# A change to a kernel

A Trainium2 kernel in raw Bass. Each change is traced through the code before it is run; then its result is given, and at the end why.

## The inputs

From the reference program:

~~~python
D_MODEL = 1024
BATCH = 1
SEQ = 1024
DEPTH = 4
DEC_BATCH = 1
DEC_SEQ = 32
PAST_LEN = 512
CHUNK = 64
N_MIXERS = 3
Q_BLOCK = 128
EPS = 1e-6
NEG = -1e30
MIX_W = D_MODEL
MEM_TOKENS = 256
MEM_HEADS = 4
MEM_HEAD_DIM = 64
MEM_W = MEM_HEADS * MEM_HEAD_DIM
BRANCH_W = MIX_W - MEM_W
GATE_W = MIX_W
A_HEADS = 12
A_HEAD_DIM = 64
A_BAND_CHUNKS = 8
A_PAST_ROWS = A_BAND_CHUNKS * CHUNK
A_REL_CLIP = 128
B_HEADS = 6
B_HEAD_DIM = 64
B_V_DIM = 2 * B_HEAD_DIM
C_HEADS = 12
C_NOPE = 64
C_ROPE = 32
C_V = 64
C_Q_LORA = 384
C_KV_LORA = 256
ROPE_BASE = 10000.0
N_A = (DEPTH + 2) // 3
N_B = (DEPTH + 1) // 3
N_C = DEPTH // 3
IN_A = 3 * A_HEADS * A_HEAD_DIM + MEM_W + GATE_W
IN_B = 2 * B_HEADS * 2 * B_HEAD_DIM + B_HEADS * B_V_DIM + MEM_W + GATE_W
IN_C = C_Q_LORA + C_KV_LORA + C_ROPE + MEM_W + GATE_W
kernel_name = "hybrid_chunk_stream_encoder_step"
~~~

The reference program's inputs, by name, type and shape:

~~~text
x_prompt: float32 [1, 1024, 1024]
x_sample: float32 [1, 32, 1024]
cache_a_k: float32 [2, 1, 512, 12, 64]
cache_a_v: float32 [2, 1, 512, 12, 64]
cache_b_k: float32 [1, 1, 512, 6, 2, 64]
cache_b_v: float32 [1, 1, 512, 6, 128]
cache_c_lat: float32 [1, 1, 512, 256]
cache_c_rope: float32 [1, 1, 512, 32]
cache_mem_k: float32 [4, 1, 256, 4, 64]
cache_mem_v: float32 [4, 1, 256, 4, 64]
mem_prompt: float32 [1, 256, 1024]
norm_g: float32 [4, 1024]
final_g: float32 [1024]
mem_norm_g: float32 [4, 1024]
w_mem_kv: float32 [4, 1024, 512]
w_out: float32 [4, 1024, 1024]
w_in_a: float32 [2, 1024, 3584]
rel_bias_a: float32 [2, 257, 12]
w_in_b: float32 [1, 1024, 3584]
lambda_b: float32 [1, 4, 64]
subln_g_b: float32 [1, 128]
w_in_c: float32 [1, 1024, 1952]
q_norm_g_c: float32 [1, 384]
kv_norm_g_c: float32 [1, 256]
w_uq_c: float32 [1, 384, 1152]
w_ukv_c: float32 [1, 256, 1536]
~~~

## The kernel

This version passes the check below. Parts that the changes do not touch are left out, as marked.

~~~python
import math
from contextlib import ExitStack
import numpy as np
import concourse.bass as bass
from concourse import mybir
F32 = mybir.dt.float32
F32R = mybir.dt.float32r
ALU = mybir.AluOpType
ACT = mybir.ActivationFunctionType
D = 1024
KT = D // 128
SEQ, DEC, PAST = 1024, 32, 512
TOK = SEQ + DEC
KEYS = TOK + PAST
MEMT = 256
CHUNK_TOK = TOK // 3
CHUNK_KEY = KEYS // 4
DEPTH, CHUNK = 4, 64
BAND = 640
EPS = 1e-6
NEG = -1e30
Q_LORA, KV_LORA, ROPE = 384, 256, 32
# ... lines 23 to 28 left out
G_NORM, G_FINAL, G_MEM, G_SUB, G_Q, G_KV = 0, 32, 40, 72, 73, 76
N_GAINS = 78
PROB = 4928
# ... lines 32 to 34 left out
        self.width = segs[-1][1] + segs[-1][2]
# ... lines 36 to 40 left out
        self.job, self.g, self.tiles, self.chunks = job, g, tiles, chunks
# ... lines 42 to 46 left out
        self.n, self.kind, self.layer, self.index, self.tile = n, kind, layer, index, tile
# ... lines 48 to 51 left out
        self.n, self.weight, self.k_tiles, self.what = n, weight, k_tiles, what
        self.a, self.cols, self.dst, self.job = a, cols, dst, job
        self.chunk, self.chunks, self.bank = chunk, chunks, bank
        self.before = None
# ... lines 56 to 60 left out
    tiles, spans = [], []
# ... lines 62 to 102 left out
        for at in sorted(x[5] for x in cells):
# ... lines 104 to 109 left out
def decoded_unit(job):
    kind = job.kind
    if kind == "M":
        segs, keys = [(MEMT, 0, MEMT)], [(2, 128), (3, 128)]
    else:
        segs, keys = [(TOK, 0, PAST), (SEQ, PAST, DEC)], [(8 + i, 128) for i in range(4)] + [(12, DEC)]
# ... lines 116 to 126 left out
    tiles = [Tile(SEQ, DEC, segs, 384 if kind == "B" else 0)]
# ... lines 128 to 131 left out
        tiles, spans = prompt_tiles(job.kind, g)
# ... lines 133 to 137 left out
THIRDS, QUARTERS, KEY_QUARTERS = (token_chunks(TOK, CHUNK_TOK), token_chunks(TOK, TOK // 4),
                                  token_chunks(KEYS, CHUNK_KEY))
OPERANDS = {
    "M": [("mq", KT, THIRDS)],
    "A": [("q", KT, THIRDS), ("k", KT, THIRDS), ("v", KT, THIRDS)],
    "C": [("uqe", 3, THIRDS), ("uqo", 3, QUARTERS), ("ck", 2, KEY_QUARTERS), ("cv", 2, KEY_QUARTERS)],
}
# ... lines 145 to 150 stand in the diff
OUT_EARLY = (6,)
class Plan:
    def __init__(self):
        self.order = []
# ... lines 155 to 161 left out
        self.stored = None
        self.last_job = {}
        self.last_side = {}
        self.sum_turns = {}
        self.gated = {}
    def phase(self, name, **more):
        more["before"] = dict(turns=self.n_turns, scores=self.n_scores, unit=self.unit_done,
                              side=self.sides[-1] if self.sides else None)
        self.order.append(("phase", self.n_phases, name, more))
        self.n_phases += 1
    def weight(self, source, index, k_tiles, late=False):
        n = len(self.weights)
        self.weights.append((source, index, k_tiles, late))
        return n
# ... lines 176 to 185 left out
        j.before = self.jobs[-1] if self.jobs else None
        j.stored_before = self.stored
        if kind in "AB":
# ... lines 189 to 204 left out
    def side(self, weight, k_tiles, what, a, cols, dst, job, chunk, chunks, bank):
        s = Side(len(self.sides), weight, k_tiles, what, a, cols, dst, job, chunk, chunks, bank)
        s.before, s.unit_before = self.bank_held[bank], self.unit_done
        self.bank_held[bank] = s
        self.sides.append(s)
        return s
# ... lines 211 to 217 stand in the diff
            s = self.side(job.operand_weights[what], kt, what, a, n, None, job, c, chunks, bank_of(len(out)))
            job.sides.setdefault(what, []).append(s)
            out.append(s)
        return out
    def part(self, s, part, parts):
        self.order.append(("part", s, part, parts))
        if part == parts - 1 and s.chunk == s.chunks - 1 and s.what != "mem":
            if s.what in ("k", "v"):
                self.order.append((s.what + "store", s.job))
            self.last_side[s.weight] = s
            self.used(s.weight)
    def scores(self, u, t):
        tile = u.tiles[t]
        n = self.n_scores
        self.n_scores += 1
        banks = (0, 1) if tile.width > 512 else (t % 2,)
# ... lines 234 to 236 left out
        tile.n, tile.after, tile.at = n, max(found) if found else None, 512 * banks[0]
# ... lines 238 to 260 left out
        order = self.order
        first = jobs[0]
# ... lines 263 to 273 left out
        if first.kind in "AB":
# ... lines 275 to 304 left out
        order = self.order
        job, n = u.job, len(u.chunks)
        at = job.units.index(u)
# ... lines 308 to 371 left out
def course():
    p = Plan()
    w8 = 16
    layers = []
    for layer, kind in enumerate(KINDS):
        x = dict(kind=kind)
        tiles = [p.weight("w8", w8 + i, KT) for i in (0, 1, 2, 3, 4, 5, 6, 8, 7, 9)]
# ... lines 379 to 388 stand in the diff
                          for i in range(6)]
            w8 += 18
        x["out"] = [p.weight("w8", w8 + i, KT, late=kind == "C" and i < 2) for i in range(KT)]
# ... lines 392 to 410 left out
    ph = p.n_phases - 1
# ... lines 412 to 417 left out
    for layer, x in enumerate(layers):
        kind = x["kind"]
        memory = [p.job("M", layer, j, 6 + j) for j in range(2)]
        mixers = [p.job(kind, layer, i, i) for i in range(6)]
# ... lines 422 to 442 left out
        if kind == "C":
# ... lines 444 to 460 stand in the diff
        if layer < DEPTH - 1:
            p.phase("memload", layer=layer + 1)
        p.phase("out", layer=layer, weights=x["out"])
# ... lines 464 to 486 left out
class Signal:
    def __init__(self, sem):
        self.sem, self.value, self.final, self.values = sem, 0, 0, {}
    def mark(self, *key, by=1):
        self.value += by
        self.values[key] = self.value
        return self.sem
    def upto(self, *key):
        return self.sem, self.values.get(key, 0) if not self.final else self.values[key]
    def all(self):
        return self.sem, self.final
# ... lines 498 to 502 left out
def encoder(nc, x_in, mem_in, w8, wc_q, wc_kv, gains_in, lambda_in, rel_in, kcache, vcache, lat_cache,
# ... lines 504 to 506 left out
    place = [-(-nc.sbuf_base // 64) * 64]
    def sbuf(name, free, dtype=F32, at=None):
        size = 4 * int(np.prod(free))
        where = place[0] if at is None else at
        if at is None:
            place[0] += -(-size // 32) * 32
        return nc.alloc_sbuf_tensor_at(name, [128, *free], dtype, offset=where)
# ... lines 514 to 517 left out
    w_raw = sbuf("w_raw", [2, KT * 128])
    w_hi = sbuf("w_hi", [2, KT * 128], F32R)
    w_lo = sbuf("w_lo", [2, KT * 128], F32R)
# ... lines 521 to 528 stand in the diff
    mem_kv = sbuf("mem_kv", [4, MEMT], F32, at=qkv_at + 32 * KT * 128)
    mem_rstd = sbuf("mem_rstd", [MEMT], F32, at=qkv_at + 32 * KT * 128 + 16 * MEMT)
# ... lines 531 to 536 stand in the diff
    prob = sbuf("prob", [PROB])
    qo_at = place[0]
    qo_sp = sbuf("q_odd_split", [2, TOK], F32R)
# ... lines 540 to 547 left out
    bias = sbuf("bias", [2 * BAND])
    ident = sbuf("ident", [128])
    ones = sbuf("ones", [128])
    gains = sbuf("gains", [N_GAINS])
# ... lines 552 to 557 left out
    neg_lam, eps_sb, sub_gain = small[:, 0:1], small[:, 1:2], small[:, 2:3]
    h_v = h_flat[:, :].rearrange("p (s k t) -> p s k t", s=2, k=KT)
    lat_v = h_flat[:, 0:4 * KEYS].rearrange("p (s k t) -> p s k t", s=2, k=2)
    cq_at = 4 * KEYS
    cq_v = h_flat[:, cq_at:cq_at + 6 * TOK].rearrange("p (s k t) -> p s k t", s=2, k=3)
# ... lines 563 to 568 stand in the diff
    vb_sp = v_flat[:, 0:2 * 13 * 128].rearrange("p (s b d) -> p s b d", s=2, b=13)
    cached_v = v_cache[:, :, :].rearrange("p b (l d) -> p b l d", l=2)
# ... lines 571 to 574 left out
    pairs = lambda x: x.rearrange("p (a b) -> p a b", a=2)
# ... lines 576 to 578 left out
    rstd = rstd_sb[:, :]
    s_ps = [ctx.enter_context(nc.psum_tensor(f"scores{i}", [128, 1024], F32)) for i in range(2)]
    t_ps = [ctx.enter_context(nc.psum_tensor(f"turned{i}", [128, 512], F32)) for i in range(2)]
    acc = [ctx.enter_context(nc.psum_tensor(f"acc{i}", [128, 512], F32)) for i in range(2)]
    pair_banks = [s_ps[i // 2][:, 512 * (i % 2):512 * (i % 2) + 512] for i in range(4)] + [t[:, :] for t in t_ps]
    signals = []
    def signal(name):
        signals.append(Signal(ctx.enter_context(nc.semaphore(name))))
        return signals[-1]
# ... lines 588 to 595 left out
    side_ready, side_read, side_turned = signal("side_ready"), signal("side_read"), signal("side_turned")
# ... lines 597 to 601 left out
    scores_ready, scores_biased = signal("scores_ready"), signal("scores_biased")
# ... lines 603 to 608 left out
    k_stored, v_stored = signal("k_stored"), signal("v_stored")
    b_squared, b_summed, b_logged, b_rooted = (signal(n) for n in ("b_squared", "b_summed", "b_logged", "b_rooted"))
    b_normed = signal("b_normed")
    squared, summed, logged, rooted = signal("squared"), signal("summed"), signal("logged"), signal("rooted")
    x_squared, x_summed = signal("x_squared"), signal("x_summed")
    out_sq_added = signal("out_sq_added")
    normed, normed_hi, normed_lo = signal("normed"), signal("normed_hi"), signal("normed_lo")
    h_lo = signal("h_lo")
    normed_stored = [signal(f"normed_stored{i}") for i in range(2)]
    y_hi, y_lo = signal("y_hi"), signal("y_lo")
    x_reloaded = [signal(f"x_reloaded{f}") for f in range(KT)]
    out_ready, out_added, x_stored = signal("out_ready"), signal("out_added"), signal("x_stored")
# ... lines 621 to 627 stand in the diff
    pair_weights = {w: (t[3]["layer"], i) for t in plan.order if t[0] == "phase" and t[2] == "pair"
                    for i, w in enumerate(t[3]["weights"])}
    def norm_plan(what, layer):
        if what == "mem":
            return [mem_x[:, k, :] for k in range(KT)], D, [(0, MEMT)], []
        if what == "h":
            return [], D, THIRDS, [(y_sb[:, k, :], G_NORM + 8 * layer + k, h_v[:, 0, k, :], h_v[:, 1, k, :], None)
                                   for k in range(KT)]
# ... lines 636 to 647 stand in the diff
        if job.kind == "M":
            return (slice(0, 256), slice(0, 2 * MEMT)) if part == 0 else (slice(256, TOK), None)
        return (slice(0, 512), slice(0, 512)) if part == 0 else (slice(512, TOK), slice(512, KEYS))
    def splits_of(job, part):
        if job.kind == "C":
            half, quarters = TOK // 2, slice(2 * part, 2 * part + 2)
# ... lines 654 to 676 left out
        at = 32 + 2 * (u.n % 4) + t
# ... lines 678 to 680 left out
    def sync_program(sp):
        sp.dma_start(mem_x[:, :, :], mem_in).then_inc(mem_loaded.mark(0, by=16), 16)
        for dst, src in ((ident[:, :], ident_in), (gains[:, :], gains_in), (slopes[:, :], slope_in),
                         (lam[:, :], lambda_in.partition_broadcast(128))):
            sp.dma_start(dst, src).then_inc(consts_loaded.mark("consts", by=16), 16)
        norm_key = None
        for item in plan.order:
# ... lines 688 to 697 left out
            elif name == "phase":
# ... lines 699 to 738 left out
                elif what == "key_rope":
                    sp.wait_ge(*rotated.upto("keys", 2))
                    sp.dma_start(rope_out, raw[1][64:96, 0:TOK]).then_inc(k_stored.mark("rope", by=16), 16)
                elif what == "out":
# ... lines 743 to 745 left out
                        sp.wait_ge(*x_stored.upto(layer - 1, KT - 1))
# ... lines 747 to 752 stand in the diff
                    sp.wait_ge(*operand_lo.upto(job.before.n, 1))
                if job.kind == "M":
                    at = 4 * job.layer + job.index
                    sp.dma_start(raw[1][:, 0:MEMT], memkv_out[:, at, :]).then_inc(kcache_loaded.mark(job.n, by=16), 16)
                    sp.dma_start(raw[1][:, MEMT:2 * MEMT], memk_cache[job.layer, job.index]).then_inc(
# ... lines 758 to 786 left out
            elif name == "kstore":
                job = item[1]
                dst, first = (k_a[job.layer // 3, job.index], PAST) if job.kind == "A" else (k_b[job.index], 0)
                sp.wait_ge(*side_read.upto(job.sides["k"][-1].n))
                sp.dma_start(dst, raw[1][:, first:TOK]).then_inc(k_stored.mark(job.n, by=16), 16)
            elif name == "vstore":
                job = item[1]
                dst, first = (v_a[job.layer // 3, job.index], PAST) if job.kind == "A" else (v_b[job.index], 0)
                sp.wait_ge(*side_read.upto(job.sides["v"][-1].n))
                sp.dma_start(dst, raw[0][:, first:TOK]).then_inc(v_stored.mark(job.n, by=16), 16)
            elif name == "square":
                _, layer, f = item
                if layer < DEPTH - 1:
                    sp.wait_ge(*out_added.upto(layer, f, 2))
                    sp.dma_start(x_scr[layer][:, f, :], y_sb[:, f, :]).then_inc(x_stored.mark(layer, f, by=16), 16)
# ... lines 802 to 807 stand in the diff
    def scalar_program(act):
# ... lines 809 to 815 stand in the diff
            if first and what in ("mq", "q", "k", "ck") and job.before is not None:
                act.wait_ge(*operand_lo.upto(job.before.n, 1))
            if first and what == "k" and job.stored_before is not None:
                act.wait_ge(*k_stored.upto(job.stored_before.n))
            if first and what == "v" and job.stored_before is not None:
# ... lines 821 to 827 stand in the diff
                act.activation(raw[1][0:64, cols], src[0:64, 0:s.cols], ACT.Copy)
                act.activation(ko_raw[0:64, s.chunk, :], src[64:128, 0:s.cols], ACT.Copy).then_inc(side_read.mark(s.n), 1)
                return
            func, scale = ACT.Copy, 1.0
            if what == "mem":
                dst = mem_kv[:, s.dst % 4, :]
# ... lines 834 to 840 stand in the diff
                dst = raw[1 if what == "k" else 0][:, cols]
            act.activation(dst, src[:, 0:s.cols], func, scale=scale).then_inc(side_read.mark(s.n), 1)
# ... lines 843 to 857 stand in the diff
            elif what == "h" and layer == 0:
                act.wait_ge(*x_summed.upto(KT - 1))
            else:
                act.wait_ge(*summed.upto("out", layer - 1))
            root = mem_rstd[:, :] if what == "mem" else rstd
            for c, (a, cols) in enumerate(chunks):
                act.activation(root[:, a:a + cols], pair_banks[c][:, 0:cols], ACT.Ln, scale=1.0 / width,
# ... lines 865 to 875 stand in the diff
                n = item[1]
                wide = 128 * plan.weights[n][2]
                act.wait_ge(*w_loaded[n % 2].upto(n))
                if n - 2 in plan.last_side and plan.last_side[n - 2].what in ("uqe", "uqo"):
                    act.wait_ge(*side_ready.upto(plan.last_side[n - 2].n))
# ... lines 881 to 885 left out
                act.activation(w_hi[:, n % 2, 0:wide], w_raw[:, n % 2, 0:wide], ACT.Copy).then_inc(whi_made.mark(n), 1)
            elif name == "phase":
                _, ph, what, more = item
# ... lines 889 to 897 stand in the diff
                        act.wait_ge(*x_stored.upto(layer - 1, KT - 1))
                    for i in range(6):
                        a, n = THIRDS[i % 3]
# ... lines 901 to 911 stand in the diff
                        if k == OUT_ORDER[-1]:
                            act.wait_ge(*o_read.upto(more["before"]["unit"].n))
                            if more["before"]["unit"].job.kind == "B":
                                act.wait_ge(*b_normed.upto(more["before"]["unit"].n))
# ... lines 916 to 921 stand in the diff
                if f >= 2:
                    act.wait_ge(*x_summed.upto(f - 2))
                act.activation(raw[f % 2][:, 0:TOK], y_sb[:, f, :], ACT.Square).then_inc(x_squared.mark(f), 1)
            elif name == "ysplit":
                _, layer, k = item
                act.wait_ge(*o_read.upto(plan.gated[layer, k].n))
# ... lines 928 to 960 left out
            elif name == "turn":
                _, u, c = item
                chunk = u.chunks[c]
                act.wait_ge(*turned.upto(chunk.a))
                if chunk.p >= 2:
                    act.wait_ge(*pv_done.upto(chunk.p - 2))
                for i, (rows, c0, n) in enumerate(chunk.rects):
                    ins = act.activation(pt[0:rows, chunk.p % 2, 0, c0:c0 + n], t_ps[chunk.a % 2][0:rows, c0:c0 + n], ACT.Copy)
                ins.then_inc(turned_hi.mark(chunk.a), 1)
# ... lines 970 to 975 stand in the diff
                    if job.before is not None:
                        act.wait_ge(*scores_ready.upto(job.before.units[-1].tiles[0].n))
                    if job.kind == "M":
                        act.wait_ge(*side_read.upto(job.sides["mq"][-1].n))
# ... lines 980 to 998 left out
            elif name == "N" and item[1].job.kind == "B":
# ... lines 1000 to 1002 left out
                act.activation(sum_square(u, t), stat[0:tile.rows, 8 + i:9 + i], ACT.Square,
                               scale=math.sqrt(128 * EPS)).then_inc(sums_squared.mark(tile.n), 1)
# ... lines 1005 to 1036 left out
    def vector_program(dve):
        dve.wait_ge(*consts_loaded.upto("consts"))
        dve.wait_ge(*ones_set.upto(0))
        for i in range(2):
            dve.tensor_tensor_reduce(out=prob[:, 4096 + 64 * i:4160 + 64 * i],
                                     in0=lam[:, 128 * i:128 * i + 64], in1=lam[:, 128 * i + 64:128 * i + 128],
                                     scale=1.0, scalar=0.0, op0=ALU.mult, op1=ALU.add,
# ... lines 1044 to 1049 left out
        norm_key = None
# ... lines 1051 to 1055 left out
        def rotate(key, x, dst, tmp):
            dve.tensor_tensor(tmp[64:96], x[96:128], rope_v[96:128], ALU.mult)
            dve.tensor_tensor(dst[64:96], x[64:96], rope_v[64:96], ALU.mult).then_inc(rotated.mark(*key, 1), 1)
            dve.wait_ge(*rotated.upto(*key, 1))
            dve.tensor_tensor(dst[64:96], dst[64:96], tmp[64:96], ALU.add).then_inc(rotated.mark(*key, 2), 1)
        for item in plan.order:
            name = item[0]
            if name == "phase":
                _, ph, what, more = item
                if what == "norm":
                    norm_key = ph
                    kind = more["what"]
                    _, _, _, steps = norm_plan(kind, more.get("layer", 0))
                    if steps:
                        dve.wait_ge(*rooted.upto(ph))
                    else:
                        mem_key = ph
                    for n, (tile, g, hi, lo, store) in enumerate(steps):
# ... lines 1074 to 1080 stand in the diff
                                                 op0=ALU.mult, op1=ALU.mult).then_inc(normed.mark(ph, n), 1)
                        if kind == "h":
                            for m in [n - 1] * (n > 0) + [n] * (n == len(steps) - 1):
                                dve.wait_ge(*normed_hi.upto(ph, m))
                                dve.tensor_tensor(steps[m][3], norm_slot(m)[0], steps[m][2].bitcast(F32),
                                                  ALU.subtract).then_inc(h_lo.mark(ph, m), 1)
                elif what == "latent_cache":
                    dve.wait_ge(*side_read.upto(more["before"]["side"].n))
# ... lines 1089 to 1111 stand in the diff
                        if k not in OUT_EARLY:
                            low_half_of_y(layer, k)
# ... lines 1114 to 1120 left out
            elif name == "part":
# ... lines 1122 to 1124 left out
                if s.what in ("uqe", "uqo") and part == parts - 1:
                    half, cols = TOK // 2, slice(s.a, s.a + s.cols)
                    if s.what == "uqe":
                        dst = qe_raw[:, cols]
                    else:
                        dst = qo_raw[:, s.a // half, s.a % half:s.a % half + s.cols]
# ... lines 1131 to 1135 left out
            elif name == "wsplit" and item[1] < 2:
                n = item[1]
                dve.wait_ge(*whi_made.upto(n))
                dve.tensor_tensor(w_lo[:, n, :], w_raw[:, n, :], w_hi[:, n, :].bitcast(F32),
                                  ALU.subtract).then_inc(wlo_made.mark(n), 1)
            elif name == "msplit" and item[1] == 0:
                _, layer, t = item
# ... lines 1143 to 1148 stand in the diff
                _, layer, k = item
                g = G_MEM + 8 * layer + k
                dve.wait_ge(*rooted.upto(mem_key))
                dve.wait_ge(*mem_loaded.upto(layer))
                dve.scalar_tensor_tensor(out=mem_x[:, k, :], in0=mem_x[:, k, :], scalar=gains[:, g:g + 1],
                                         in1=mem_rstd[:, :], op0=ALU.mult, op1=ALU.mult).then_inc(
# ... lines 1155 to 1266 left out
    def pool_program(pool):
        norm_key = None
        pool.memset(ones[:, :], 1.0)
        pool.memset(eps_sb, EPS).then_inc(ones_set.mark(0), 1)
        for item in plan.order:
            name = item[0]
            if name == "wsplit" and item[1] >= 2:
# ... lines 1274 to 1276 left out
                pool.tensor_tensor(w_lo[:, n % 2, 0:wide], w_raw[:, n % 2, 0:wide],
                                   w_hi[:, n % 2, 0:wide].bitcast(F32), ALU.subtract).then_inc(wlo_made.mark(n), 1)
            elif name == "phase":
# ... lines 1280 to 1290 stand in the diff
                    pool.memset(v_hi[:, :, :, 64:128].bitcast(F32), 1.0).then_inc(ones_set.mark("values"), 1)
                elif what == "latent_cache":
                    pool.wait_ge(*latcache_hi.upto(0))
                    pool.tensor_tensor(lat_v[:, 1, :, TOK:KEYS], c_cache[:, :, :], lat_v[:, 0, :, TOK:KEYS].bitcast(F32),
                                       ALU.subtract).then_inc(latcache_lo.mark(0), 1)
# ... lines 1296 to 1310 left out
            elif name == "vconv":
                job = item[1]
                pool.wait_ge(*vcached_hi.upto(job.n))
                hi, lo = halves_of_v(job.kind, 128, 8, 4)
# ... lines 1315 to 1321 left out
    def tensor_program(pe):
        pe.wait_ge(*consts_loaded.upto("consts"))
        pe.wait_ge(*ones_set.upto(0))
        norms = {}
# ... lines 1326 to 1335 left out
        def sums(chunks, squares, first, last):
            for c, (a, n) in enumerate(chunks):
                ins = pe.matmul(pair_banks[c][:, 0:n], ones[:, :], squares[:, a:a + n], start=first, stop=last)
            return ins
# ... lines 1340 to 1360 left out
        for item in plan.order:
            name = item[0]
            if name == "phase":
                _, ph, what, more = item
                before = more.get("before")
                if what == "norm":
                    norms[more["what"]] = ph
                    tiles, _, chunks, _ = norm_plan(more["what"], more.get("layer", 0))
                    if tiles and before["scores"]:
# ... lines 1370 to 1385 stand in the diff
                    turn_free(before["turns"] - 2)
# ... lines 1387 to 1390 left out
            elif name == "outtile":
                _, layer, f, w = item
                pe.wait_ge(*whi_made.upto(w))
                for c, (a, n) in enumerate(THIRDS):
# ... lines 1395 to 1397 left out
                    for y, (ws, xs) in enumerate(PASSES):
                        if c == 0 and ws == 1:
                            pe.wait_ge(*wlo_made.upto(w))
                        for k in range(KT):
# ... lines 1402 to 1407 stand in the diff
                if f == 0:
                    pe.wait_ge(*rooted.upto(norms["mem"]))
                ins = sums(THIRDS, raw[f % 2], f == 0, f == KT - 1)
                ins.then_inc(x_summed.mark(f), 1)
            elif name == "outsum":
                _, layer, half = item
# ... lines 1414 to 1419 left out
            elif name == "part":
# ... lines 1421 to 1423 left out
                if part == 0:
                    if s.what == "mem":
                        if s.dst > 3 and s.chunk < 2:
                            pe.wait_ge(*out_added.upto(s.dst // 4 - 1, KT - 1, 1 + s.chunk))
                        pe.wait_ge(*mw_hi_made.upto(s.dst // 4, s.dst % 4))
                        pe.wait_ge(*mem_lo_made.upto(s.dst // 4, KT - 1))
                    elif s.chunk == 0:
                        pe.wait_ge(*whi_made.upto(s.weight))
# ... lines 1432 to 1437 stand in the diff
                        pe.wait_ge(*wlo_made.upto(s.weight))
                    ins = pe.matmul(acc[s.bank][:, 0:s.cols], w[ws][:, 128 * k:128 * k + 128], x(xs, k),
# ... lines 1440 to 1442 left out
            elif name == "S":
# ... lines 1444 to 1449 stand in the diff
                    pe.wait_ge(*operand_lo.upto(job.n, 1))
                if tile.after is not None:
                    pe.wait_ge(*scores_biased.upto(tile.after, 1))
# ... lines 1453 to 1463 left out
            elif name == "turn":
                _, u, c = item
                chunk = u.chunks[c]
# ... lines 1467 to 1534 left out
        s.final, s.value = s.value, 0
# ... lines 1536 to 1554 left out
    half = ROPE // 2
# ... lines 1556 to 1559 left out
    rope = np.ones((128, TOK), np.float32)
# ... lines 1561 to 1563 left out
    return dict(ident=np.eye(128, dtype=np.float32), dist=dist, cmask=cmask, rope=rope,
                slopes=np.ascontiguousarray(np.broadcast_to(slopes, (128, 6))))
# ... lines 1566 to 1572 left out
    cols = lambda first: slice(first, first + 128)
    w8 = []
    for layer in range(DEPTH):
        w8 += [_weight_tile(a["w_mem_kv"][layer], cols(128 * t)) for t in range(4)]
    swapped = np.r_[ROPE // 2:ROPE, 0:ROPE // 2]
    for layer, kind in enumerate(KINDS):
# ... lines 1579 to 1601 left out
        w8=np.stack(w8),
        wc_q=np.stack([_weight_tile(uq[:, h], cols(0)) for h in range(12)]),
        wc_kv=np.stack([_weight_tile(ukv[:, p, :, part].reshape(KV_LORA, 128), cols(0))
                        for p in range(6) for part in range(2)]),
# ... lines 1606 to 1633 left out
    lat, rope = r["lat_out"].T, r["rope_out"].T
# ... lines 1635 to 1643 left out
~~~

## The check

Each version is built for the chip and then run in the instruction-level simulator with its race detector on. The run must end, and the outputs must be finite and agree with the reference within bounds. A version can fail by a data race, a semaphore race, a deadlock, NaN or inf, wrong values, a read of memory that it has not written, or a refusal by the build. The simulator fills memory that was never written with NaN and refuses most reads of bytes that still belong to an earlier tile.

## Change 1, to the kernel above

~~~diff
--- before.py
+++ after.py
@@ -145,6 +145,7 @@
 OPERANDS["B"] = OPERANDS["A"]
 C_ORDER = [("uqe", 0), ("ck", 0), ("uqe", 1), ("uqe", 2), ("ck", 1), ("uqo", 0), ("ck", 2), ("uqo", 1), ("ck", 3),
            ("uqo", 2), ("uqo", 3), ("cv", 0), ("cv", 1), ("cv", 2), ("cv", 3)]
+LATENT_ORDER = (5, 0, 1, 2, 3, 4)
 BESIDE = {"M": (0, 1, 1, 0, 0), "A": (2, 1, 3, 2, 1), "B": (2, 1, 3, 2, 1), "C": (3, 3, 5, 3, 1)}
 AHEAD = {"M": 1, "A": 0, "B": 0, "C": 0}
 OUT_ORDER = (6, 7, 0, 1, 2, 3, 4, 5)
@@ -211,7 +212,7 @@
     def operand_sides(self, job, bank_of):
         listed = [(what, kt, c, len(chunks), a, n) for what, kt, chunks in OPERANDS[job.kind]
                   for c, (a, n) in enumerate(chunks)]
-        if job.kind == "C":
+        if job.kind == "C" and job.index:
             listed.sort(key=lambda x: C_ORDER.index((x[0], x[2])))
         out = []
         for what, kt, c, chunks, a, n in listed:
@@ -379,10 +380,11 @@
         x["gates"], x["mq"] = tiles[:7] + tiles[8:9], tiles[7:8] + tiles[9:]
         w8 += 10
         if kind == "C":
-            x["latents"] = [p.weight("w8", w8 + i, KT) for i in range(6)]
+            x["latents"] = [p.weight("w8", w8 + i, KT) for i in LATENT_ORDER]
             w8 += 6
-            x["pairs"] = [dict(uqe=p.weight("wc_q", 2 * i, 3), ck=p.weight("wc_kv", 2 * i, 2),
-                               uqo=p.weight("wc_q", 2 * i + 1, 3), cv=p.weight("wc_kv", 2 * i + 1, 2))
+            source = dict(uqe=("wc_q", 0, 3), uqo=("wc_q", 1, 3), ck=("wc_kv", 0, 2), cv=("wc_kv", 1, 2))
+            x["pairs"] = [{what: p.weight(source[what][0], 2 * i + source[what][1], source[what][2])
+                           for what in (("uqe", "ck", "uqo", "cv") if i else ("uqe", "uqo", "ck", "cv"))}
                           for i in range(6)]
         else:
             x["pairs"] = [{what: p.weight("w8", w8 + 3 * i + c, KT) for c, what in enumerate("qkv")}
@@ -444,17 +446,31 @@
             p.stream(memory)
             p.phase("latents", weights=x["latents"])
             n = 0
-            for t, w in enumerate(x["latents"]):
+            for t, w in zip(LATENT_ORDER, x["latents"]):
                 for c, (a, cols) in enumerate(THIRDS):
                     p.part(p.side(w, KT, "latent", a, cols, t, None, c, 3, n % 2), 0, 1)
                     n += 1
+                    p.order += {(3, 0): [("csquare", "cq", 0), ("csquare", "cq", 1)],
+                                (3, 1): [("csum", "cq", 0), ("csum", "cq", 1), ("csquare", "cq", 2)],
+                                (3, 2): [("csum", "cq", 2), ("croot", "cq")] + [("cscale", "cq", k) for k in range(3)],
+                                (4, 0): [("csquare", "lat", 0)],
+                                (4, 1): [("csum", "lat", 0)]}.get((t, c), [])
+                if t == 5:
+                    p.phase("key_rope")
+            p.order += [("chalves", "cq", k) for k in range(3)]
+            p.order.append(("csquare", "lat", 1))
             p.phase("latent_cache")
-            p.phase("norm", what="cq")
-            p.phase("norm", what="lat")
-            p.phase("key_rope")
-            for s in p.operand_sides(mixers[0], lambda c: c % 2):
+            for i, s in enumerate(p.operand_sides(mixers[0], lambda c: c % 2)):
                 p.part(s, 0, 1)
-            p.order += [("bprep", mixers[0]), ("conv", mixers[0], 0), ("conv", mixers[0], 1)]
+                if i == 0:
+                    p.order += [("csum", "lat", 1), ("croot", "lat")]
+                if i == 2:
+                    p.order += [("cscale", "lat", 0), ("cscale", "lat", 1)]
+                if i == 4:
+                    p.order += [("chalves", "lat", 0), ("chalves", "lat", 1)]
+                if i == 10:
+                    p.order += [("bprep", mixers[0]), ("conv", mixers[0], 0)]
+            p.order.append(("conv", mixers[0], 1))
             p.stream(mixers, x["out"][:2])
         else:
             p.stream(memory + mixers)
@@ -521,8 +537,11 @@
     qkv_at = place[0]
     q_sp = sbuf("q_split", [2, TOK], F32R)
     k_sp = sbuf("k_split", [2, KEYS], F32R)
+    v_at = place[0]
     v_flat = sbuf("v_split", [3 * 13 * 128], F32R)
-    c_tmp = sbuf("c_latents", [6, TOK], F32, at=qkv_at)
+    c_latents = sbuf("c_latents", [2, TOK], F32, at=qkv_at)
+    c_rope = sbuf("c_rope", [TOK], F32, at=v_at)
+    assert 4 * TOK <= 4 * 13 * 128
     mw_raw = sbuf("mw_raw", [4, KT * 128], F32, at=qkv_at)
     mw_lo = sbuf("mw_lo", [4, KT * 128], F32R, at=qkv_at)
     mw_hi = sbuf("mw_hi", [4, KT * 128], F32R, at=qkv_at + 16 * KT * 128)
@@ -531,6 +550,8 @@
     assert qkv_at + 32 * KT * 128 + 20 * MEMT <= place[0]
     raw = [sbuf("raw0", [KEYS]), sbuf("raw1", [KEYS])]
     c_cache = sbuf("c_cache", [2, PAST], at=place[0])
+    c_queries = sbuf("c_queries", [3, TOK], F32, at=place[0] + 8 * PAST)
+    assert 2 * PAST + 3 * TOK <= PROB
     mem_x = sbuf("mem_x", [KT, MEMT], F32, at=place[0])
     mem_lo = sbuf("mem_lo", [KT, MEMT], F32R, at=place[0])
     mem_hi = sbuf("mem_hi", [KT, MEMT], F32R, at=place[0] + 4 * KT * MEMT)
@@ -563,6 +584,7 @@
     ko_at = cq_at + 6 * TOK
     ko_v = h_flat[:, ko_at:ko_at + 2 * KEYS].rearrange("p (s t) -> p s t", s=2)
     qe_raw = sbuf("q_even_raw", [TOK], F32, at=h_at + 4 * (ko_at + 2 * KEYS))
+    c_tile = [c_queries[:, k, :] for k in range(3)] + [c_latents[:, k, :] for k in range(2)] + [c_rope[:, :]]
     split_v = lambda x: x.rearrange("p (b l d) -> p b l d", l=2, d=64)
     v_lo = split_v(v_flat[:, 0:13 * 128])
     v_hi = v_flat[:, 13 * 128:].rearrange("p (b l d) -> p b l d", l=2, d=128)
@@ -621,7 +643,9 @@
     memkv_stored, rotated = signal("memkv_stored"), signal("rotated")
     latcache_loaded, rope_loaded, latcache_hi, latcache_lo = (
         signal(n) for n in ("latcache_loaded", "rope_loaded", "latcache_hi", "latcache_lo"))
-    keys_roped = signal("keys_roped")
+    keys_roped, odd_keys = signal("keys_roped"), signal("odd_keys")
+    c_squared, c_summed, c_logged, c_rooted = (signal(n) for n in ("c_squared", "c_summed", "c_logged", "c_rooted"))
+    c_normed, c_hi, c_lo, lat_stored = (signal(n) for n in ("c_normed", "c_hi", "c_lo", "lat_stored"))
     plan = course()
     out_tile = {w: (m["layer"], f) for t in plan.order if t[0] == "phase" and t[2] == "out"
                 for m in (t[3],) for f, w in enumerate(m["weights"])}
@@ -636,12 +660,10 @@
         if what == "final":
             return [], D, THIRDS, [(y_sb[:, k, :], G_FINAL + k, None, None, y_out[k * 128:(k + 1) * 128, :])
                                    for k in range(KT)]
+    def latent_steps(what):
         if what == "cq":
-            return [c_tmp[:, k, :] for k in range(3)], Q_LORA, THIRDS, [
-                (c_tmp[:, k, :], G_Q + k, cq_v[:, 0, k, :], cq_v[:, 1, k, :], None) for k in range(3)]
-        return [c_tmp[:, 3 + k, :] for k in range(2)], KV_LORA, THIRDS, [
-            (c_tmp[:, 3 + k, :], G_KV + k, lat_v[:, 0, k, 0:TOK], lat_v[:, 1, k, 0:TOK],
-             lat_out[k * 128:(k + 1) * 128, :]) for k in range(2)]
+            return [(c_tile[k], G_Q + k, cq_v[:, 0, k, :], cq_v[:, 1, k, :]) for k in range(3)], Q_LORA
+        return [(c_tile[3 + k], G_KV + k, lat_v[:, 0, k, 0:TOK], lat_v[:, 1, k, 0:TOK]) for k in range(2)], KV_LORA
     def norm_slot(n):
         return raw[n % 2][:, 0:TOK], 2
     def key_parts(job, part):
@@ -747,6 +769,10 @@
                     for f in range(KT):
                         sp.wait_ge(*y_lo.upto(layer, f))
                         sp.dma_start(y_sb[:, f, :], src[:, f, :]).then_inc(x_reloaded[f].mark(layer, by=16), 16)
+            elif name == "cscale" and item[1] == "lat":
+                k = item[2]
+                sp.wait_ge(*c_normed.upto("lat", k))
+                sp.dma_start(lat_out[k * 128:(k + 1) * 128, :], c_tile[3 + k]).then_inc(lat_stored.mark(k, by=16), 16)
             elif name == "kload":
                 job = item[1]
                 if job.before is not None:
@@ -802,6 +828,7 @@
         sp.wait_ge(*normed_stored[0].all())
         sp.wait_ge(*normed_stored[1].all())
         sp.wait_ge(*k_stored.all())
+        sp.wait_ge(*lat_stored.all())
         sp.wait_ge(*v_stored.all())
         sp.wait_ge(*memkv_stored.all())
         sp.wait_ge(*x_stored.all())
@@ -809,7 +836,6 @@
         act.preload_act_table_set("natural_log_exp_and_others")
         act.wait_ge(*lam_dots.upto(1))
         act.activation(small[:, 5:7], small[:, 3:5], ACT.Exp).then_inc(lam_exps.mark(0), 1)
-        norm_before = None
         def read_side(s):
             src, cols = acc[s.bank], slice(s.a, s.a + s.cols)
             job, what, first = s.job, s.what, s.chunk == 0
@@ -821,7 +847,7 @@
                 act.wait_ge(*v_stored.upto(job.stored_before.n))
             if first and what in ("v", "cv"):
                 act.wait_ge(*turned.upto(last_turn(job.before)))
-            if what == "latent" and s.dst == 0 and first:
+            if what == "latent" and s.dst == LATENT_ORDER[0] and first:
                 act.wait_ge(*o_read.upto(s.unit_before.n))
             act.wait_ge(*side_ready.upto(s.n))
             if what == "ck":
@@ -834,7 +860,7 @@
             elif what == "gate":
                 dst, func = y_sb[:, s.dst, cols], ACT.Silu
             elif what == "latent":
-                dst = c_tmp[:, s.dst, cols]
+                dst = c_tile[s.dst][:, cols]
             elif what in ("mq", "q"):
                 dst, scale = q_raw[:, cols], SCALE_64
             else:
@@ -843,15 +869,11 @@
         def norm(ph, what, layer):
             tiles, width, chunks, steps = norm_plan(what, layer)
             n = sum(c for _, c in chunks)
-            if norm_before is not None and tiles:
-                act.wait_ge(*(normed_lo if len(tiles) == 2 else h_lo).upto(*norm_before))
             if what == "mem":
                 act.wait_ge(*mem_loaded.upto(0))
             for k, tile in enumerate(tiles):
                 if k >= 2:
                     act.wait_ge(*summed.upto(ph, k - 2))
-                if what == "lat" and k < 2:
-                    act.wait_ge(*(normed_lo if len(tiles) == 2 else h_lo).upto(*norm_before))
                 act.activation(raw[k % 2][:, 0:n], tile, ACT.Square).then_inc(squared.mark(ph, k), 1)
             if tiles:
                 act.wait_ge(*summed.upto(ph, len(tiles) - 1))
@@ -865,11 +887,6 @@
                                bias=eps_sb).then_inc(logged.mark(ph, c), 1)
             act.wait_ge(*logged.upto(ph, len(chunks) - 1))
             act.activation(root[:, 0:n], root[:, 0:n], ACT.Exp, scale=-0.5).then_inc(rooted.mark(ph), 1)
-            for i, step in enumerate(steps):
-                if what != "h" and step[2] is not None:
-                    act.wait_ge(*normed.upto(ph, i))
-                    act.activation(step[2], norm_slot(i)[0], ACT.Copy).then_inc(normed_hi.mark(ph, i), 1)
-            return (ph, len(steps) - 1) if steps else norm_before
         for item in plan.order:
             name = item[0]
             if name == "wsplit":
@@ -889,9 +906,7 @@
                 if what == "norm":
                     if more["what"] == "h":
                         h_steps = norm_plan("h", more["layer"])[3]
-                    norm_before = norm(ph, more["what"], more.get("layer", 0))
-                    if more["what"] == "final":
-                        norm_before = None
+                    norm(ph, more["what"], more.get("layer", 0))
                 elif what == "pair_read":
                     layer = more["layer"]
                     if layer:
@@ -901,11 +916,6 @@
                         act.wait_ge(*pair_ready.upto(layer, i))
                         act.activation(y_sb[:, 6 + i // 3, a:a + n], pair_banks[i][:, 0:n], ACT.Silu).then_inc(
                             pair_read.mark(layer, i), 1)
-                elif what == "key_rope":
-                    act.wait_ge(*normed_stored[0].upto(norm_before[0], 0))
-                    act.wait_ge(*normed_stored[1].upto(norm_before[0], 1))
-                    act.wait_ge(*normed_lo.upto(*norm_before))
-                    act.wait_ge(*keys_roped.upto("lo"))
                 elif what == "out":
                     layer = more["layer"]
                     for k in OUT_ORDER:
@@ -916,6 +926,34 @@
                         if k not in OUT_EARLY:
                             act.wait_ge(*o_read.upto(plan.gated[layer, k].n))
                             act.activation(h_v[:, 0, k, :], y_sb[:, k, :], ACT.Copy).then_inc(y_hi.mark(layer, k), 1)
+            elif name == "csquare":
+                _, what, k = item
+                if (what, k) == ("cq", 1):
+                    act.wait_ge(*k_stored.upto("rope"))
+                if (what, k) == ("cq", 0):
+                    act.wait_ge(*keys_roped.upto("lo"))
+                if (what, k) == ("cq", 2):
+                    act.wait_ge(*c_summed.upto("cq", 0))
+                if what == "lat":
+                    act.wait_ge(*c_summed.upto("cq", 2 - k))
+                act.activation(raw[k % 2][:, 0:TOK], latent_steps(what)[0][k][0], ACT.Square).then_inc(
+                    c_squared.mark(what, k), 1)
+            elif name == "croot":
+                what = item[1]
+                steps, width = latent_steps(what)
+                act.wait_ge(*c_summed.upto(what, len(steps) - 1))
+                if what == "lat":
+                    act.wait_ge(*c_normed.upto("cq", 2))
+                for c, (a, cols) in enumerate(THIRDS):
+                    act.activation(rstd[:, a:a + cols], pair_banks[c][:, 0:cols], ACT.Ln, scale=1.0 / width,
+                                   bias=eps_sb).then_inc(c_logged.mark(what, c), 1)
+                act.wait_ge(*c_logged.upto(what, 2))
+                act.activation(rstd, rstd, ACT.Exp, scale=-0.5).then_inc(c_rooted.mark(what), 1)
+            elif name == "chalves":
+                _, what, k = item
+                tile, _, hi, _ = latent_steps(what)[0][k]
+                act.wait_ge(*c_normed.upto(what, k))
+                act.activation(hi, tile, ACT.Copy).then_inc(c_hi.mark(what, k), 1)
             elif name == "xsquare":
                 f = item[1]
                 act.wait_ge(*x_reloaded[f].upto("x"))
@@ -970,6 +1008,8 @@
             elif name == "conv":
                 _, job, part = item
                 if part == 0:
+                    if job.kind == "C" and job.index == 0:
+                        act.wait_ge(*lat_stored.upto(1))
                     if job.kind == "M" and job.index == 0:
                         act.wait_ge(*memkv_stored.upto(job.layer))
                         act.wait_ge(*rstd_stored.upto("mem"))
@@ -1074,7 +1114,7 @@
                         w = tile.shape[-1]
                         slot, slots = norm_slot(n)
                         if n >= slots and hi is not None:
-                            dve.wait_ge(*(h_lo if kind == "h" else normed_lo).upto(ph, n - slots))
+                            dve.wait_ge(*h_lo.upto(ph, n - slots))
                         if n >= 2 and store is not None:
                             dve.wait_ge(*normed_stored[n % 2].upto(ph, n - 2))
                         dve.scalar_tensor_tensor(out=slot, in0=tile, scalar=gains[:, g:g + 1], in1=rstd[:, 0:w],
@@ -1089,23 +1129,22 @@
                     dve.wait_ge(*latcache_loaded.upto("lat"))
                     dve.wait_ge(*rope_loaded.upto("rope"))
                     dve.tensor_copy(lat_v[:, 0, :, TOK:KEYS], c_cache[:, :, :]).then_inc(latcache_hi.mark(0), 1)
+                    dve.wait_ge(*keys_roped.upto("lo"))
+                    for half in range(2):
+                        dve.tensor_copy(ko_v[64:128, half, :], k_sp[64:128, half, :].bitcast(F32)).then_inc(
+                            odd_keys.mark(half), 1)
                 elif what == "key_rope":
-                    dve.wait_ge(*normed_stored[0].upto(norm_key, 0))
-                    dve.wait_ge(*normed_stored[1].upto(norm_key, 1))
-                    dve.wait_ge(*normed_lo.upto(norm_key, 1))
-                    rotate(("keys",), pairs(c_tmp[:, 5, :]), pairs(raw[1][:, 0:TOK]), pairs(raw[0][:, 0:TOK]))
+                    dve.wait_ge(*rope_loaded.upto("rope"))
+                    dve.wait_ge(*side_read.upto(more["before"]["side"].n))
+                    rotate(("keys",), pairs(c_rope[:, :]), pairs(raw[1][:, 0:TOK]), pairs(raw[0][:, 0:TOK]))
                     dve.wait_ge(*rotated.upto("keys", 2))
-                    for i, keys in enumerate((k_sp, ko_v)):
-                        for row in (64, 96):
-                            dve.tensor_copy(keys[row:row + 32, 0, :], raw[1][64:96, :]).then_inc(keys_roped.mark("hi", i), 1)
-                    for i, keys in enumerate((k_sp, ko_v)):
-                        dve.wait_ge(*keys_roped.upto("hi", i))
-                        dve.tensor_tensor(keys[64:96, 1, :], raw[1][64:96, :], keys[64:96, 0, :].bitcast(F32),
-                                          ALU.subtract).then_inc(keys_roped.mark("first lo", i), 1)
-                    for i, keys in enumerate((k_sp, ko_v)):
-                        dve.wait_ge(*keys_roped.upto("first lo", i))
-                        dve.tensor_copy(keys[96:128, 1, :], keys[64:96, 1, :].bitcast(F32)).then_inc(keys_roped.mark("lo"), 1)
-                    dve.wait_ge(*k_stored.upto("rope"))
+                    for row in (64, 96):
+                        dve.tensor_copy(k_sp[row:row + 32, 0, :], raw[1][64:96, :]).then_inc(keys_roped.mark("hi"), 1)
+                    dve.wait_ge(*keys_roped.upto("hi"))
+                    dve.tensor_tensor(k_sp[64:96, 1, :], raw[1][64:96, :], k_sp[64:96, 0, :].bitcast(F32),
+                                      ALU.subtract).then_inc(keys_roped.mark("first lo"), 1)
+                    dve.wait_ge(*keys_roped.upto("first lo"))
+                    dve.tensor_copy(k_sp[96:128, 1, :], k_sp[64:96, 1, :].bitcast(F32)).then_inc(keys_roped.mark("lo"), 1)
                 elif what == "out":
                     layer = more["layer"]
                     for k in OUT_ORDER:
@@ -1143,6 +1182,17 @@
                 dve.wait_ge(*mw_hi_made.upto(layer, t))
                 dve.tensor_tensor(mw_lo[:, t, :], mw_raw[:, t, :], mw_hi[:, t, :].bitcast(F32),
                                   ALU.subtract).then_inc(mw_lo_made.mark(layer, t), 1)
+            elif name == "cscale":
+                _, what, k = item
+                tile, g, _, _ = latent_steps(what)[0][k]
+                dve.wait_ge(*c_rooted.upto(what))
+                dve.scalar_tensor_tensor(out=tile, in0=tile, scalar=gains[:, g:g + 1], in1=rstd,
+                                         op0=ALU.mult, op1=ALU.mult).then_inc(c_normed.mark(what, k), 1)
+            elif name == "chalves":
+                _, what, k = item
+                tile, _, hi, lo = latent_steps(what)[0][k]
+                dve.wait_ge(*c_hi.upto(what, k))
+                dve.tensor_tensor(lo, tile, hi.bitcast(F32), ALU.subtract).then_inc(c_lo.mark(what, k), 1)
             elif name == "ysplit":
                 low_half_of_y(*item[1:])
             elif name == "mnorm":
@@ -1280,11 +1330,6 @@
                 _, ph, what, more = item
                 if what == "norm":
                     norm_key = ph
-                    for n, (_, _, hi, lo, _) in enumerate(norm_plan(more["what"], more.get("layer", 0))[3]):
-                        if hi is not None and more["what"] != "h":
-                            pool.wait_ge(*normed_hi.upto(ph, n))
-                            pool.tensor_tensor(lo, norm_slot(n)[0], hi.bitcast(F32),
-                                               ALU.subtract).then_inc(normed_lo.mark(ph, n), 1)
                 elif what == "operands" and more["kind"] == "C":
                     pool.wait_ge(*normed_hi.upto(norm_key, KT - 1))
                     pool.wait_ge(*memkv_stored.upto(more["layer"]))
@@ -1370,16 +1415,12 @@
                         pe.wait_ge(*scores_biased.upto(before["scores"] - 1, 1))
                     for k in range(len(tiles)):
                         pe.wait_ge(*squared.upto(ph, k))
-                        if more["what"] == "lat" and k == 0:
-                            pe.wait_ge(*rooted.upto(norms["cq"]))
                         sums(chunks, raw[k % 2], k == 0, k == len(tiles) - 1).then_inc(summed.mark(ph, k), 1)
                 elif what == "pair":
                     layer = more["layer"]
                     pair(more["weights"], h_v, range(KT), normed_hi, h_lo, norms["h"], lambda i, c: pair_ready.mark(layer, 3 * i + c))
-                elif what == "key_rope":
-                    pe.wait_ge(*normed_lo.upto(norms["cq"], 2))
-                    pe.wait_ge(*normed_lo.upto(norms["lat"], 1))
-                    pe.wait_ge(*latcache_lo.upto(0))
+                elif what == "latents":
+                    scores_read = before["scores"] - 1
                 elif what == "out":
                     layer = more["layer"]
                     pe.wait_ge(*scores_biased.upto(before["scores"] - 1, 1))
@@ -1402,6 +1443,12 @@
                             ins = pe.matmul(acc[i % 2][:, 0:n], (w_hi, w_lo)[ws][:, w % 2, 128 * k:128 * k + 128],
                                             h_v[:, xs, k, a:a + n], start=k == 0 and y == 0, stop=k == KT - 1 and y == 2)
                     ins.then_inc(out_ready.mark(layer, f, c), 1)
+            elif name == "csum":
+                _, what, k = item
+                pe.wait_ge(*c_squared.upto(what, k))
+                if k == 0:
+                    pe.wait_ge(*(scores_biased.upto(scores_read, 1) if what == "cq" else c_logged.upto("cq", 2)))
+                sums(THIRDS, raw[k % 2], k == 0, k == len(latent_steps(what)[0]) - 1).then_inc(c_summed.mark(what, k), 1)
             elif name == "xsquare":
                 f = item[1]
                 pe.wait_ge(*x_squared.upto(f))
@@ -1432,6 +1479,11 @@
                     held_free(s.before)
                 for k, y in products[len(products) * part // parts:len(products) * (part + 1) // parts]:
                     ws, xs = PASSES[y]
+                    if s.what == "uqe" and s.job.index == 0 and s.chunk == 0 and ws == 0:
+                        pe.wait_ge(*(c_hi, c_lo)[xs].upto("cq", k))
+                    if s.what == "ck" and s.job.index == 0 and s.chunk == 0 and y == k == 0:
+                        pe.wait_ge(*c_lo.upto("lat", 1))
+                        pe.wait_ge(*latcache_lo.upto(0))
                     if k == 0 and ws == 1 and s.what == "mem":
                         pe.wait_ge(*mw_lo_made.upto(s.dst // 4, s.dst % 4))
                     elif k == 0 and ws == 1 and s.chunk == 0:
@@ -1444,6 +1496,9 @@
                 _, u, t = item
                 tile, job = u.tiles[t], u.job
                 if t == 0 and u is job.units[0]:
+                    if job.kind == "C" and job.index == 0:
+                        pe.wait_ge(*keys_roped.upto("lo"))
+                        pe.wait_ge(*odd_keys.upto(1))
                     pe.wait_ge(*pair_read.upto(job.layer, 5))
                     pe.wait_ge(*operand_lo.upto(job.n, 0))
                 if t == 0 and u is job.units[1]:
~~~

### Trace

1. The diff, hunk by hunk.
 - `LATENT_ORDER`: latent tiles are computed 5,0,1,2,3,4.
 - `operand_sides`: job 0 of kind C keeps the listed order.
 - `course`: weights are reordered, and `csquare`, `csum`, `croot`, `cscale`, `chalves` go among the sides. `key_rope` follows tile 5.
 - Buffers: `c_latents` on `q_sp`, `c_rope` on `v_flat`, `c_queries` on `prob` after `c_cache`.
 - Signals: `odd_keys`, `c_squared` to `c_lo`, `lat_stored`. `norm_plan` loses cq and lat.
 - sync: lat stores from `c_tile`, with a final wait.
 - scalar: `norm_before` and its waits go; new items and a `lat_stored` wait in `conv`.
 - vector: new `key_rope`, copies to `ko_v`, `cscale`, `chalves`.
 - pool: the `normed_lo` subtraction goes.
 - tensor: `csum`, gates before `uqe`, `ck` and the first S, and `scores_read`.

2. Buffers. `c_latents` is 2*1056*4 = 8448 bytes, exactly `q_sp`. `k_sp` is therefore free for `key_rope` during the latents. `c_rope` takes 4224 bytes, below the 6656 of `v_lo`, so the ones in `v_hi` stay. `c_queries` starts 8*512 = 4096 bytes into `prob`, the end of `c_cache`. 1024+3168 = 4192 floats fit in 4928. No new SBUF is taken.

3. Are the old readers gone? The first latent side waits `o_read.upto(s.unit_before.n)` under `s.dst == LATENT_ORDER[0]`, which is tile 5, the first issued. The last memory unit has then finished with `prob`, `q_sp`, `k_sp` and `v_flat`. DVE reaches `k_sp` only after `side_read` of tile 5's third chunk. Closed.

4. Weight order. Job 0 lists uqe (3 sides), uqo (4), ck (4), cv (4): i = 0..2, 3..6, 7..10, 11..14. The weights are made uqe, uqo, ck, cv. For later jobs the old order remains. `chalves lat` stands after i=4, before ck at i=7. `conv 0` stands after i=10, once q and k are complete.

5. Rope on `raw`. `rotate` uses raw[1] and raw[0] rows 64:96. `csquare cq 0` writes raw[0] after `keys_roped.upto("lo")`; `cq 1` writes raw[1] after `k_stored.upto("rope")`. `keys_roped` counts 1,2 for "hi", 3, 4, and each wait names the latest. Could the rope load stand behind sync's `key_rope` wait? The load is in left-out lines, so no deadlock can be claimed.

6. Sums. cq 0,1,2 use raw[0], raw[1], raw[0], and cq 2 waits `c_summed("cq",0)`. lat 0 waits `c_summed("cq",2)`, lat 1 waits `("cq",1)`: each is the last reader of its slot. PE starts cq after `scores_biased`, and lat after `c_logged("cq",2)`, so the Ln reads of the three banks are complete. Sides use `acc`, other banks. `rstd` is overwritten for lat only after `c_normed("cq",2)`.

7. Who writes the tiles that ACT squares? ACT itself: `act.activation(dst, src..., func, scale=scale).then_inc(side_read.mark(s.n), 1)`. Number the latent sides 0..17: tile 5 is 0-2, tile 0 is 3-5, tile 1 is 6-8, tile 2 is 9-11, tile 3 is 12-14, tile 4 is 15-17. Banks are n % 2. PE must have the previous holder's `side_read` before side n, so ACT's wait on `side_ready(n)` proves `side_read(n-2)`.
 - cq 0 and 1, after side 12: side 10 is proved, sides 3-8 needed. Closed.
 - cq 2, after side 13: side 11 is proved, 11 needed. Closed exactly.
 - lat 0, after side 15: only 13 is proved by banks, 14 needed. Between them, `croot cq` issues three Ln after side 14's copy and waits `c_logged("cq",2)`. ACT is strict FIFO, by the Trainium skill's tensor engine page, so this later completion covers side 14. Closed.

8. lat 1, after side 17: 17 is needed and banks prove 15. The items between are three `chalves cq` and the square. `chalves` waits `c_normed.upto("cq", k)`, produced by `cscale` before side 15. The square waits `c_summed.upto("cq", 1)`, produced after side 13. Neither depends on sides 16 or 17. `c_normed` has no later mark at that point.
 The weight split that may follow side 17 waits `w_loaded`, and `side_ready` only when the older weight is uqe or uqo. Here it is "latent". Even `side_ready(17)` would come before ACT's own write. The rest of that block is left out.

9. Does a same-engine read after write need a wait? The skill's Vector engine page measures a ScalarE accumulator output read stale by the next op's scale without a semaphore, and says an intervening DVE op can hide such staleness on the chip. That is not an ordering edge. The code guards its own engine: `act.wait_ge(*logged...)` before Exp, and `act.wait_ge(*side_read.upto(job.sides["mq"][-1].n))` in `conv`, a wait on ACT's own mark. The old lat path waited on the halves of cq before squaring, and those waits have gone. The read of `c_latents[:,1,704:1056]` after side 17 has no visible edge.

10. Halves and scaling. `cscale` writes in place on DVE; `chalves` on ACT waits `c_normed`, and DVE waits `c_hi`. cq halves enter `h_flat` after ACT saw `side_ready(17)`, so PE has finished with `h_v`. `latent_cache` writes `lat_v` and `ko_v` after `side_read` of side 17, and that DVE wait gives ACT nothing. `cscale lat` follows `c_rooted`, which needs the squares completed.

11. PE gates. uqe waits `c_hi`/`c_lo` of cq per k; ck waits `c_lo("lat",1)` and `latcache_lo`; the first S waits `keys_roped` and `odd_keys`. `conv 0` overwrites `q_sp` after `lat_stored.upto(1)`, value 32, the full count of both stores. No cycle appears: `csum lat 1` and `croot lat` follow side i=0, which DVE reads.

12. Weighing. Buffers, banks, counts and gates close. What stays open is ACT's square of tile 4 against ACT's copy of side 17, with only unrelated activations between. Values would most likely be right in the simulator, so the race detector would be the first to object. Doubt remains over the unseen split waits and over how strictly the detector treats one engine's queue. The forecast is a data race on `c_latents`.

Verdict before the run: it fails with a data race (chance of passing: 36 in 100).

### Result

The version failed with a data race.

~~~text
RaceCondition: Single-core race (core 0)
READ(c_latents_57) without proper synchronization with prior op WRITE(c_latents_57) which is Activation instruction #1293, but this READ is only synchronized with Activation instructions through #1292.
Prior Instruction I-3736 : ACT Activation wait:S[side_ready]>=209 out=[dt.float32@c_latents_57_set+1408:[[2112, 128], [1, 352]]] in=[dt.float32@acc0_set:[[512, 128], [1, 352]], 0, 1, 0] func=ActivationFunctionType.Copy  update:S[side_read]++1
Current Instruction I-3748 : ACT Activation wait:S[c_summed]>=2 out=[dt.float32@raw1_65_set:[[1568, 128], [1, 1056]]] in=[dt.float32@c_latents_57_set+1056:[[2112, 128], [1, 1056]], 0, 1, 0] func=ActivationFunctionType.Square  update:S[c_squared]++1
~~~

## Trying a fix

Steps 9 and 12 found it. `c_latents` at +1408 is `c_latents[:,1,704:1056]`, side 17's copy, instruction #1293; the Square of tile 4, waiting `c_summed` >= 2, is covered only through #1292. A wait on `side_read` of the last latent side is missing.

~~~diff
--- before.py
+++ after.py
@@ -937,4 +937,6 @@
                 if what == "lat":
                     act.wait_ge(*c_summed.upto("cq", 2 - k))
+                if (what, k) == ("lat", 1):
+                    act.wait_ge(*side_read.upto(max(s.n for s in plan.sides if s.what == "latent")))
                 act.activation(raw[k % 2][:, 0:TOK], latent_steps(what)[0][k][0], ACT.Square).then_inc(
                     c_squared.mark(what, k), 1)
~~~

Side 17 is the last latent side, and `N_C` is 1, so the maximum names its mark. The copy raises `side_read` on completion and precedes the wait in ACT's queue, so the edge is complete and no cycle arises. The other four squares keep the edges of steps 7 and 8, and no buffer or count changes. The main risk is a second fault past this point, around the earlier `conv` of job 0, whose waits are partly left out. Chance of passing: 76 in 100.

The patched version passed the check.

The patched version passed, though it was not run on a chip. The patch cures the fault: the square reads all of tile 4, and the new wait covers all three copies into it, so no part of the change is given up. The first try's "side 17's copy" is wrong: 1408 = 1056 + 352, so the named copy is side 16, columns 352:704, on `acc0`. The mark of side 17 covers both. The edges of the other four squares stand in step 7; step 8 is about the square of tile 4. The feared `conv` fault did not show.

## Why change 1 failed

The rule comes from the message: a read needs a synchronised completion even of its own engine's write. Before the change, DVE waited for the last latent side in `latent_cache`, then made `normed`, and ACT's square waited on `normed_lo` behind it.

For the chip, the Trainium skill's Vector engine page measures a stale read on ScalarE for an accumulator output that the next op uses as its scale. At least three activations stand between here; harm is unclear.

The trace in hindsight. The forecast was right: steps 8 and 9 decided it, finding no wait before the square of tile 4 that proves ACT's copy of side 17.

Step 12 is false in "What stays open is ACT's square of tile 4 against ACT's copy of side 17". Sides 16 and 17 are both open, since the banks prove only 15, and the message names 16.

The result settles step 12's doubt about one engine's queue: the detector does object. The rope load in step 5 and the split waits in step 8 rested on left-out lines; the message shows that no wait there covered side 16, and the pass of the patched version shows no deadlock over the rope load.

To carry over. When a reordering puts an engine's read after its own writes and drops the old waits, list every write the read covers and find the latest completion that the engine has waited for, directly or through another engine. A bank wait on the producer proves only an older write.
